# A change to a kernel

A Trainium2 kernel in raw Bass. Each change is traced through the code before it is run; then its result is given, and at the end why.

## The inputs

From the reference program:

~~~python
D_MODEL = 1024
BATCH = 1
SEQ = 256
DEPTH = 2
PLE_DIM = 256
ROPE_THETA = 500000.0
NORM_EPS = 1e-6
Q_BLOCK = 128
DA_HEADS = 4
DA_DQK = 64
DA_DV = 2 * DA_DQK
DA_ROT = DA_DQK // 4
SSD_HEADS = 8
SSD_HEADDIM = 64
SSD_DINNER = SSD_HEADS * SSD_HEADDIM
SSD_GROUPS = 2
SSD_DSTATE = 128
SSD_CONV = 4
SSD_CHUNK = 128
SSD_CONV_DIM = SSD_DINNER + 2 * SSD_GROUPS * SSD_DSTATE
GLA_HEADS = 4
GLA_DK = 64
GLA_DV = 128
GLA_GATE_RANK = 16
GLA_GATE_NORMALIZER = 16.0
GLA_CHUNK = 64
DA_WIDTH = DA_HEADS * DA_DV
GLA_WIDTH = GLA_HEADS * GLA_DV
MIX_WIDTH = DA_WIDTH + SSD_DINNER + GLA_WIDTH
D_FF = -(-8 * D_MODEL // (3 * 256)) * 256
IN_SIZES = (
    DA_HEADS * 2 * DA_DQK,
    DA_HEADS * 2 * DA_DQK,
    DA_WIDTH,
    SSD_DINNER,
    SSD_CONV_DIM,
    SSD_HEADS,
    GLA_HEADS * GLA_DK,
    GLA_HEADS * GLA_DK,
    GLA_WIDTH,
    GLA_WIDTH,
    GLA_GATE_RANK,
)
IN_COLS = sum(IN_SIZES)
IN_SPLITS = tuple(int(v) for v in np.cumsum(IN_SIZES)[:-1])
DEPTH_2 = 4
def setup_inputs(seed=0):
    out = dict(first_inputs(seed))
    for name, value in second_inputs(seed + 1).items():
        if name != "x":
            out[name + "_2"] = value
    return out
def setup_inputs(seed=0):
    import zlib
    import numpy as np
    out = dict(_drawn_inputs(seed))
    spreads = {}
    factors = {'da_q_norm': 5.793,
     'da_k_norm': 5.641,
     'da_lambda_q1': 4.074,
     'da_lambda_k2': 3.647,
     'da_sub_norm': 5.756,
     'ssd_conv_b': 2.928,
     'ssd_norm': 4.26,
     'gla_b_gate': 8.0,
     'gla_norm': 7.303,
     'ffn_norm': 3.312,
     'norm_gain_2': 7.431,
     'moba_qk_gain_2': 8.0,
     'swa_qk_gain_2': 8.0,
     'swa_sinks_2': 200.0}
    for name, (base, spread) in spreads.items():
        noise = np.random.default_rng([zlib.crc32(name.encode()), seed]).standard_normal(out[name].shape)
        drawn = base * np.exp(spread * noise) if base else spread * noise
        out[name] = __import__('jax').numpy.asarray(drawn.astype(out[name].dtype))
    for name, factor in factors.items():
        out[name] = (out[name] * factor).astype(out[name].dtype)
    return out
~~~

## The kernel

This version passes the check below. Parts that the changes do not touch are left out, as marked.

~~~python
import math
from contextlib import ExitStack
import numpy as np
import concourse.bass as bass
from concourse import mybir
F32 = mybir.dt.float32
F32R = mybir.dt.float32r
BF16 = mybir.dt.bfloat16
I32 = mybir.dt.int32
ALU = mybir.AluOpType
ACT = mybir.ActivationFunctionType
AX = mybir.AxisListType.X
P = 128
D = 1024
KT = D // P
S = 256
TT = S // P
FF = 2816
NF = FF // P
DEPTH = 2
DEPTH_2 = 4
EPS = 1e-6
BIG = 1.0e30
OFF_DA_Q, OFF_DA_K, OFF_DA_V = 0, 512, 1024
OFF_Z, OFF_X, OFF_B, OFF_C, OFF_DT = 1536, 2048, 2560, 2816, 3072
OFF_GQ, OFF_GK, OFF_GV, OFF_GG, OFF_LR = 3080, 3336, 3592, 4104, 4616
HEAD_SCALE = 64 ** -0.5
ADA_TILES = 6 * KT
TWO_PI_PARTS = (6.28125, 0.0019340515136718750, 1.2556659146e-06)
def constants():
# ... lines 31 to 37 left out
    def turn(half, width):
        m = np.zeros((P, P))
        for b in range(0, P, 64):
            for d in range(half):
                m[b + d + half, b + d] = -1.0
                m[b + d, b + d + half] = 1.0
        return m
# ... lines 45 to 50 left out
    keep = np.tile((np.arange(S) % 64 != 0) * 1.0, (P, 1))
# ... lines 52 to 60 left out
    at, cols = {}, 0
    for name, a in parts.items():
        at[name] = (cols, cols + a.shape[1])
        cols += a.shape[1]
    return np.concatenate([a.astype(np.float32) for a in parts.values()], 1), at
ATT_STEP = dict(v_copied=1, pv_done=1, y_ready=1, scores=2, qk_ready=1, y_high=1)
NORMED = dict(qk_sq=1, qk_ss=1, qk_rs=1, qk_n=1, qk_rot=1, negmax=2, exps=2)
KINDS = {
# ... lines 69 to 73 left out
SSD = dict.fromkeys("""ssd_z ssd_conv ssd_u ssd_ln ssd_da ssd_act ssd_cum ssd_cumc ssd_xtok ssd_cb ssd_xe ssd_st
                       ssd_m ssd_stc ssd_y ssd_yg ssd_sq ssd_ss ssd_rs ssd_yn""".split(), 1) | dict(ssd_dif=2, ssd_dec=2)
GLA = dict.fromkeys("""gla_lr gla_pgk gla_u gla_ls gla_scan gla_ked gla_e gla_ev gla_dec gla_kee gla_tr gla_kt gla_att
                       gla_attm gla_states gla_st gla_o gla_sq gla_ss gla_rs gla_yn""".split(), 1)
ADA_SLOTS = 4
ADA_BLOCK = ADA_SLOTS * P
ADA_BLOCKS = 6 * D // ADA_BLOCK
SLOT_MIX, SLOT_PLE, SLOT_ADA, SLOT_FF, SLOT_SMALL = 0, 2, 4, 8, 11
N_SLOTS = 15
PART_DOWN = 4
PART_LAST = 2
def split_index(what, f):
    if what == "down":
        return 3 * f + (4 if f < NF - 1 else 2) if isinstance(f, int) else 3 * f + 4
    if isinstance(f, int) and f == 0:
        return 0 if what == "gate" else 1
    return 3 * f - (1 if what == "gate" else 0)
def segments(att, n):
    if att != "swa":
        return [(0, 1, None, True, True, True), (1, n - 1, None, True, True, True), (n - 1, n, None, True, False, False)]
    half = n // 2
    return [(0, 1, 0, True, False, True), (1, half - 1, 0, False, False, True), (half - 1, half, 0, False, True, True),
            (half, half + 1, 1, True, False, True), (half + 1, n - 1, 1, False, False, True),
            (n - 1, n, 1, False, False, False)]
def schedule():
    phases, at = [], {}
    def phase(kind, counts, **more):
        phases.append((kind, dict(at), more))
        for k, v in counts.items():
            at[k] = at.get(k, 0) + v
    def slots(base, uses):
        return {f"slot{base + n}": u for n, u in enumerate(uses)}
    def split(uses):
        return {f"{k}{n}": u for n, u in enumerate(uses) for k in ("slot", "high", "unit_done")}
    def norm(split="", **more):
        counts = dict(squares=4, sumsq=1, rstd=1)
        if split != "ffn" or more["stack"] == 1:
            counts.update(h_ready=KT)
        if more["gain"][0] == "two":
            counts.update(h_scaled=KT)
        if split:
            counts.update(h_high=KT, h_parts=KT)
        if split == "ffn":
            counts.update(w_high=2, **slots(SLOT_FF, [1, 1]))
        phase("norm", counts, split=split, **more)
    def attention(kind, n, **more):
        counts = {k: v * n for k, v in KINDS[kind].items()}
        counts.update(split([n] * 4))
        if kind == "swa":
            counts.update(extra1=2, extra2=2, slot1=2, high1=2, unit_done1=2, slot2=2, v_copied=2)
        counts.update(high2=0, unit_done2=0)
        phase("att", counts, att=kind, n=n, **more)
    def add(**more):
        phase("add", dict(x_ready=4, tiles_done=3), **more)
    def ffn(ada=None, **more):
        counts = dict(silu_ready=NF, mid=NF, mid_high=NF, mid_ready=NF, up_done=NF, down_done=NF,
                      w_high=3 * NF - 2, **slots(SLOT_FF, [NF - 1, NF - 1, NF]))
        if ada is not None:
            counts.update(ada_sums=ADA_BLOCKS, ada_stored=ADA_BLOCKS, **slots(SLOT_ADA, [ADA_BLOCKS] * ADA_SLOTS))
        start = dict(at)
        phase("ffn", counts, ada=ada, **more)
        return start
    phase("setup", dict(x_ready=4))
    for l in range(DEPTH):
        norm(gain=("attn", l), split="att", att="da", layer=l)
        if l == 0:
            phase("setup_2", {})
        attention("da", 4, layer=l)
        for g in range(2):
            phase("ssd", dict(SSD, **slots(SLOT_MIX, [1] * 8), **slots(SLOT_SMALL, [1])), layer=l, g=g)
        for g in range(2):
            phase("gla", dict(GLA, **slots(SLOT_MIX, [1] * 8), **slots(SLOT_SMALL + 1, [1])), layer=l, g=g)
        add(gate=None, last=("slot7", 1))
        norm(gain=("ffn", l), split="ffn", layer=l, stack=1)
        ada_at = ffn(ada=l, layer=l, stack=1)
        add(gate=None, last=("down_done", 0))
        phase("ada_units", {}, ada=l, start=ada_at)
        phase("ple", dict(ple_t=1, ple_tc=1, ple_s=KT, ple_d=KT, x_ready=4,
                          **slots(SLOT_SMALL + 2, [4] * 2), **slots(SLOT_PLE, [4] * 2)), layer=l, start=ada_at)
        phase("ada_end", {}, ada=l, start=ada_at)
    ada_at = None
    for l in range(DEPTH_2):
        kind = ("sb", "moba", "swa")[l % 3]
        norm(gain=("two", l, 0), split="att", att=kind, layer=l)
        if ada_at:
            phase("ada_units", {}, ada=l + 1, start=ada_at)
        attention(kind, 8, layer=l)
        if ada_at:
            phase("ada_end", {}, ada=l + 1, start=ada_at)
        add(gate=(l, 2), last=("unit_done3", 0))
        norm(gain=("two", l, 1), split="ffn", layer=l, stack=2)
# ... lines 165 to 168 left out
        add(gate=(l, 5), last=("down_done", 0))
    phase("store", dict())
    return phases
def two_stacks(nc, a, table_dram, cols, out):
    phases = schedule()
    ctx = ExitStack()
    with ctx:
        ctx.enter_context(nc.allow_non_contiguous_dma(reason="small parameters"))
        def sb(name, shape, dt=F32):
            return ctx.enter_context(nc.sbuf_tensor(name, shape, dt))
        const = sb("const", [P, table_dram.shape[1]])
        xT = sb("xT", [P, KT, S])
        hT = sb("hT", [P, KT, S])
        sqT = sb("sqT", [P, KT, S])
# ... lines 183 to 252 left out
        acc = ctx.enter_context(nc.psum_tensor("acc", [P, KT, S], F32))
        bank = ctx.enter_context(nc.psum_tensor("bank", [P, 4, 512], F32))
        names = sorted({k for _, at, _ in phases for k in at if not k.startswith(("slot", "extra", "high", "unit_done"))})
        sem = {k: ctx.enter_context(nc.semaphore(k)) for k in names}
        slot_full = [ctx.enter_context(nc.semaphore(f"slot_full{n}")) for n in range(N_SLOTS)]
        slot_used = [ctx.enter_context(nc.semaphore(f"slot_used{n}")) for n in range(N_SLOTS)]
        slot_high = [ctx.enter_context(nc.semaphore(f"slot_high{n}")) for n in range(SLOT_FF)]
        unit_done = [ctx.enter_context(nc.semaphore(f"unit_done{n}")) for n in range(SLOT_FF)]
        loaded = ctx.enter_context(nc.semaphore("loaded"))
        x_loaded = ctx.enter_context(nc.semaphore("x_loaded"))
        p_loaded = ctx.enter_context(nc.semaphore("p_loaded"))
        consts_ready = ctx.enter_context(nc.semaphore("consts_ready"))
        params_turned = ctx.enter_context(nc.semaphore("params_turned"))
        params_ready = ctx.enter_context(nc.semaphore("params_ready"))
        x_turned = ctx.enter_context(nc.semaphore("x_turned"))
        rows_ready = ctx.enter_context(nc.semaphore("rows_ready"))
        small_ready = ctx.enter_context(nc.semaphore("small_ready"))
        small_exp = ctx.enter_context(nc.semaphore("small_exp"))
        cact_ready = ctx.enter_context(nc.semaphore("cact_ready"))
        rope_ready = ctx.enter_context(nc.semaphore("rope_ready"))
        reduced = ctx.enter_context(nc.semaphore("reduced"))
        stored = ctx.enter_context(nc.semaphore("stored"))
        def C(name, lo=0, hi=None):
            b, e = cols[name]
            return const[:, b + lo:(e if hi is None else b + hi)]
        def B(n, lo=0, hi=512):
            return bank[:, n, lo:hi]
        def per_head(ap, n):
            return ap.unsqueeze(2).broadcast_to([ap.shape[0], ap.shape[1], n])
        def per_tile(ap, n):
            return ap.unsqueeze(1).broadcast_to([ap.shape[0], n, ap.shape[1]])
        def gain_of(gain):
            if gain[0] == "attn":
                return pcol[:, 0, 8 * gain[1]:8 * gain[1] + 8]
            if gain[0] == "ffn":
                return pcol[:, 0, 16 + 8 * gain[1]:24 + 8 * gain[1]]
            return mod_gain[:, gain[1], gain[2], :]
        CONV_B, C_ROW, SSD_G = 96, 112, 120
        CONV_W, B_GATE, GLA_G, DA_SUB, DA_Q, DA_K, MOBA_G, SWA_G = 0, 64, 68, 70, 72, 74, 76, 78
        N_B = 80
        def qk_gains(kind, l):
            q, k = {"da": (DA_Q + l, DA_K + l), "moba": (MOBA_G, MOBA_G + 1), "swa": (SWA_G, SWA_G + 1)}[kind]
            return pcol[:, 1, q:q + 1], pcol[:, 1, k:k + 1]
        def rows(n, lo, hi):
            return prow[lo:hi, n, :]
        def over(ap, shape):
            return ap.unsqueeze(0).broadcast_to(shape)
        def twice(ap, rows_n):
            return ap.unsqueeze(1).broadcast_to([rows_n, 2, 64])
# ... lines 302 to 330 left out
        block = ctx.enter_context(nc.Block())
        @block.sync
        def _(sp):
            def unit(w, row_tiles, col, width=P):
                return w[0:row_tiles * P, bass.ds(col, width)].rearrange("(k p) c -> p k c", p=P)
            def mix_slot(n):
                return wslot[:, n, :].rearrange("p (k c) -> p k c", k=KT)
            def load(n, dst, src, uses):
                sp.wait_ge(slot_used[n], uses)
                sp.dma_start(dst, src).then_inc(slot_full[n], 16)
            def ada_unit(ada, n, col, need):
                src = a["ada_w_2"][ada][2 * P * n:2 * P * n + 2 * P, bass.ds(col, ADA_BLOCK)]
                load(SLOT_ADA + n, wslot[:, SLOT_ADA + n, :].rearrange("p (j c) -> p j c", j=2),
                     src.rearrange("(j p) c -> p j c", p=P), need)
            def att_weights(kind, l):
                if kind == "da":
                    return a["w_in"][l], a["w_out"][l], (OFF_DA_Q, OFF_DA_K, OFF_DA_V)
                return a[kind + "_w_in_2"][l // 3], a[kind + "_w_out_2"][l // 3], (0, D, D + P if kind == "swa" else 2 * D)
            def kv_load(w, n, kv, need):
                src = unit(w, KT, D + P * (n - 1) + 64 * kv, 64)
                sp.wait_ge(slot_used[n], need)
                for half in range(2):
                    sp.dma_start(mix_slot(n)[:, :, 64 * half:64 * half + 64], src).then_inc(slot_full[n], 16)
            def ffn_weights(ph):
                names = ("w_ffn_gate", "w_ffn_up", "w_ffn_down") if ph["stack"] == 1 else \
                    ("ffn_w_gate_2", "ffn_w_up_2", "ffn_w_down_2")
                return [a[n][ph["layer"]] for n in names]
# ... lines 358 to 417 left out
                    def two_steps(cols, rows, need, acol, aneed):
                        for b in range(2):
                            if cols[b] is not None:
                                load(g_s, mix_slot(g_s), unit(wg, KT, cols[b]), need[b])
                                load(u_s, mix_slot(u_s), unit(wu, KT, cols[b]), need[2 + b])
                            load(d_s, wslot[:, d_s, :], wd[bass.ds(rows[b], P), :], need[4 + b])
                            if ada is not None:
                                for n in range(2 * b, 2 * b + 2):
                                    ada_unit(ada, n, acol, aneed[n])
# ... lines 427 to 458 left out
        def _(pe):
            for n in range(N_SLOTS):
                pe.sem_inc(slot_used[n], 1)
            def wk(n, k):
                return wslot[:, n, P * k:P * k + P]
            def feature_tile(n, dst, uses, at=None):
                pe.wait_ge(slot_full[n], uses)
                for k in range(KT):
                    if at is not None:
                        pe.wait_ge(sem["h_ready"], at + k + 1)
                    mm = pe.matmul(dst, wk(n, k), hT[:, k, :], start=(k == 0), stop=(k == KT - 1))
                mm.then_inc(slot_used[n], 1)
                return mm
            def token_tiles(n, dst, uses):
                pe.wait_ge(slot_full[n], uses)
                for t in range(TT):
                    for k in range(KT):
                        mm = pe.matmul(dst(t), hT[:, k, P * t:P * t + P], wk(n, k), start=(k == 0), stop=(k == KT - 1))
                mm.then_inc(slot_used[n], 1)
            def three(dst, w, cols, hi, lo, start, stop):
                pe.matmul(dst, w_hi[:, w, cols], hi, start=start, stop=False, skip_group_check=True)
                pe.matmul(dst, w_hi[:, w, cols], lo, start=False, stop=False, skip_group_check=True)
                return pe.matmul(dst, w_lo[:, w, cols], hi, start=False, stop=stop, skip_group_check=True)
            def ada_sum(at, block):
                s = SLOT_ADA + ADA_SLOTS - 1
                pe.wait_ge(slot_used[s], at.get(f"slot{s}", 0) + block + 2)
                pe.wait_ge(consts_ready, 1)
                for m in range(ADA_SLOTS):
                    mm = pe.matmul(B(3, m, m + 1), ada_rows[:, P * m:P * m + P], C("ones", 0, 1), start=True, stop=True)
                mm.then_inc(sem["ada_sums"], 1)
            def k_cols(k):
                return slice(P * k, P * k + P)
            def split_tile(n, part, dst, ready, first=None):
                pe.wait_ge(slot_used[n], ready)
                for k in range(KT):
                    if first is not None:
                        pe.wait_ge(sem["h_parts"], first + k + 1)
                    mm = three(dst, part, k_cols(k), h_hi[:, k, :], h_lo[:, k, :], k == 0, k == KT - 1)
                mm.then_inc(unit_done[n], 1)
            def split_out(part, last=False):
                for m in range(KT):
                    mm = three(acc[:, m, :], part, k_cols(m), y_hi[:, 0:S], y_lo[:, 0:S], False, False)
                    tile_added(mm, m, last)
                return mm
            def clear_acc():
                for m in range(4):
                    pe.matmul(acc[:, 2 * m:2 * m + 2, :].rearrange("p m s -> p (m s)"), zero[0:1, 0:P], zero[0:1, :],
                              start=True, stop=False, skip_group_check=True)
            def tile_added(mm, m, last):
                if last and m in (1, 3, 5):
                    mm.then_inc(sem["tiles_done"], 1)
            def add_out(n, y, last=False):
                for m in range(KT):
                    mm = pe.matmul(acc[:, m, :], wk(n, m), y, start=False, stop=False, skip_group_check=True)
                    tile_added(mm, m, last)
                mm.then_inc(slot_used[n], 1)
            pe.wait_ge(consts_ready, 1)
            pe.wait_ge(x_loaded, 32)
            ident = C("ident")
            for m in range(KT):
                for t in range(TT):
                    mm = pe.transpose(acc[:, m, P * t:P * t + P], x_rows[:, t, P * m:P * m + P], ident)
            mm.then_inc(x_turned, 1)
            pe.wait_ge(loaded, 16 * len(loads))
# ... lines 523 to 525 left out
            def attention(ph, at):
# ... lines 527 to 530 left out
                def proj_qk(i, ki, fresh, first):
                    h = g("h_parts") - KT if first else None
                    split_tile(0, 0, B(0, 0, 256), g("slot0") + i + 2, h)
                    if fresh:
                        split_tile(1, 1, B(0, 256, 512), g("slot1") + ki + 2)
                def scores(i):
                    pe.wait_ge(sem["qk_ready"], g("qk_ready") + i + 1)
                    pe.wait_ge(consts_ready, 1)
                    for hh in range(2):
                        r = slice(64 * hh, 64 * hh + 64)
                        if att == "sb":
                            pe.matmul(bank[:, 2 + hh, 0:256], qk[r, 256:384], qk[r, 0:256], start=True, stop=True)
                            mm = pe.matmul(bank[:, 2 + hh, 256:384], qk[r, 384:512], qk[r, 128:256], start=True, stop=True)
                        else:
                            pe.matmul(bank[:, 2 + hh, 0:128], qk[r, 0:128], qk[r, 256:384], start=True, stop=True)
                            mm = pe.matmul(bank[:, 2 + hh, 128:384], qk[r, 128:256], qk[r, 256:512], start=True, stop=True)
                        mm.then_inc(sem["scores"], 1)
# ... lines 548 to 563 left out
                def values(i, vi):
                    heads = 1 if att == "da" else 2
                    width = P // heads
                    pe.wait_ge(sem["v_copied"], g("v_copied") + vi + 1)
                    pe.wait_ge(sem["pt_ready"], g("pt_ready") + heads * i + heads)
                    pe.wait_ge(consts_ready, 1)
                    for hh in range(heads):
                        c = slice(width * hh, width * hh + width)
                        pe.matmul(bank[c, y_bank, 0:256], v_sb[:, 0, c], pt[:, hh, 0:256], start=True, stop=False)
                        mm = pe.matmul(bank[c, y_bank, 128:256], v_sb[:, 1, c], pt[:, hh, 256:384], start=False, stop=True)
                    mm.then_inc(sem["pv_done"], 1)
                def proj_v(i, t):
                    if t == 0:
                        loads = 32 if att == "swa" else 16
                        pe.wait_ge(slot_full[2], 16 * (g("slot2") + g("extra2")) + loads * (i + 1))
                        if isinstance(i, int):
                            pe.wait_ge(sem["h_ready"], g("h_ready"))
                    for k in range(KT):
                        mm = pe.matmul(B(1, 256 + P * t, 384 + P * t), hT[:, k, P * t:P * t + P], wk(2, k),
                                       start=(k == 0), stop=(k == KT - 1))
                    if t == 1:
                        mm.then_inc(slot_used[2], 1)
                def norm_sums(i, width):
                    pe.wait_ge(sem["qk_sq"], g("qk_sq") + i + 1)
                    pe.matmul(B(2, 0, width), C("halves"), sq2[:, 0:width], start=True, stop=True).then_inc(sem["qk_ss"], 1)
                def out_sums(i):
                    pe.wait_ge(sem["y_sq"], g("y_sq") + i + 1)
                    pe.matmul(B(2, 0, 256), C("ones"), ysq[:, 0:256], start=True, stop=True).then_inc(sem["y_ss"], 1)
                def out(i, last=False):
                    pe.wait_ge(slot_used[3], g("slot3") + i + 2)
                    pe.wait_ge(sem["y_ready"], g("y_ready") + i + 1)
                    split_out(PART_DOWN, last).then_inc(unit_done[3], 1)
                def whole(i, prior, kv, fresh, new_kv, more):
                    ki = i if kv is None else kv
                    vi = prior if kv is None else kv - 1 if fresh else kv
# ... lines 599 to 639 left out
                values(last, 1 if att == "swa" else last)
                if att == "da":
                    pe.wait_ge(sem["pt_ready"], g("pt_ready") + n)
                    out_sums(last)
                out(last, att != "da")
            for kind, at, ph in phases:
                g = lambda k: at.get(k, 0)
                full = lambda n: 16 * (g(f"slot{n}") + g(f"extra{n}") + 1)
                if kind == "norm":
                    for k in range(KT):
                        if k % 2 == 0:
                            pe.wait_ge(sem["squares"], g("squares") + k // 2 + 1)
                        mm = pe.matmul(B(0, 0, 256), C("ones"), sqT[:, k, :], start=(k == 0), stop=(k == KT - 1))
                    mm.then_inc(sem["sumsq"], 1)
                    clear_acc()
                elif kind == "att":
                    attention(ph, at)
                elif kind == "ssd":
                    if ph["g"] == 0:
                        for n in range(2):
                            feature_tile(n, B(0, 256 * n, 256 * n + 256), full(n))
# ... lines 661 to 772 left out
                elif kind == "ffn":
                    ada = ph["ada"]
                    def up(f, b, first=False):
                        for n in range(2):
                            s = SLOT_FF + n
                            pe.wait_ge(slot_used[s], g(f"slot{s}") + f + 1)
                            for k in range(KT):
                                if first and n == 0:
                                    pe.wait_ge(sem["h_parts"], g("h_parts") - KT + k + 1)
                                mm = three(B(b, 256 * n, 256 * n + 256), 2 * b + n, slice(P * k, P * k + P),
                                           h_hi[:, k, :], h_lo[:, k, :], k == 0, k == KT - 1)
                        mm.then_inc(sem["up_done"], 1)
                    def down(f, b, part=PART_DOWN, last=False):
                        s = SLOT_FF + 2
                        pe.wait_ge(slot_used[s], g(f"slot{s}") + f + 2)
                        pe.wait_ge(sem["mid_ready"], g("mid_ready") + f + 1)
                        for m in range(KT):
                            mm = three(acc[:, m, :], part, slice(P * m, P * m + P), mid_hi[:, b, :], mid_lo[:, b, :],
                                       False, False)
                            tile_added(mm, m, last)
                        mm.then_inc(sem["down_done"], 1)
                    def two_chunks(i, block):
                        up(2 * i + 1, 1)
                        if block is not None and ada is not None:
                            ada_sum(at, block)
                        down(2 * i, 0)
                        up(2 * i + 2, 0)
                        down(2 * i + 1, 1)
# ... lines 801 to 811 left out
                elif kind == "ada_end":
                    if at.get("ple_d"):
                        pe.wait_ge(sem["ple_d"], at["ple_d"])
                    ada_sum(ph["start"], ADA_BLOCKS - 1)
                elif kind == "ple":
                    l = ph["layer"]
                    pe.wait_ge(p_loaded, 16 * (l + 1))
                    for kk in range(2):
                        for t in range(TT):
                            mm = pe.transpose(B(2, 256 * kk + P * t, 256 * kk + P * t + P), p_rows[:, t, P * kk:P * kk + P], ident)
                    mm.then_inc(sem["ple_t"], 1)
                    pe.wait_ge(sem["x_ready"], g("x_ready"))
                    pe.wait_ge(sem["ple_tc"], g("ple_tc") + 1)
                    def ple_tile(i, b, reused):
                        if reused:
                            pe.wait_ge(sem["ple_d"], 2 * i + (g("ple_d") + b - 1))
                        s = SLOT_PLE + b
                        pe.wait_ge(slot_full[s], 16 * (g(f"slot{s}") + i + 1))
# ... lines 830 to 839 left out
                    ple_tile(0, 0, False)
                    pe.wait_ge(sem["ada_stored"], ph["start"].get("ada_stored", 0) + ADA_BLOCKS - 1)
                    ple_tile(0, 1, False)
                    with pe.Fori(1, KT // 2) as i:
                        for b in range(2):
                            ple_tile(i, b, True)
                elif kind == "store":
                    pe.wait_ge(sem["x_ready"], g("x_ready"))
                    for t in range(TT):
                        for m in range(KT):
# ... lines 850 to 852 left out
        def _(act):
# ... lines 854 to 857 left out
            def copy(dst, src):
                return act.activation(dst, src, ACT.Copy)
            def inverse_root(dst, src, n):
                act.activation(dst, src, ACT.Ln, scale=1.0 / n, bias=epst[:, 0:1])
                act.drain()
                return act.activation(dst, dst, ACT.Exp, scale=-0.5)
            def log_one_plus_exp(tmp, src, scale=1.0):
                act.activation(tmp, src, ACT.Abs, scale=scale)
                act.drain()
                act.activation(tmp, tmp, ACT.Exp, scale=-1.0)
                act.drain()
                return act.activation(tmp, tmp, ACT.Ln, bias=1.0)
            def load_p(l):
                act.dma_start(p_rows[:, :, :], a["p"][l, 0].rearrange("(t p) d -> p t d", p=P)).then_inc(p_loaded, 16)
            LN_EXP = "natural_log_exp_and_others"
            act.wait_ge(x_turned, 1)
            load_p(0)
            def mix_high(n, part, loads):
                act.wait_ge(slot_full[n], loads)
                copy(w_hi[:, part, :], wslot[:, n, :]).then_inc(slot_high[n], 1)
            def unit_loads(at, att, n, i):
                return 16 * (at.get(f"slot{n}", 0) + at.get(f"extra{n}", 0)) + (32 if att == "swa" and n == 1 else 16) * (i + 1)
            def attention(ph, at):
# ... lines 881 to 883 left out
                heads = 1 if att == "da" else 2
                def whole(i, prior, kv, fresh, new_kv, more):
                    ki = i if kv is None else kv
                    width = 512 if fresh else 256
                    if i is not None:
# ... lines 889 to 892 left out
                        else:
                            act.activation(sq2[:, 0:width], B(0, 0, width), ACT.Square).then_inc(sem["qk_sq"], 1)
                    if prior is not None:
                        for hh in range(heads):
# ... lines 897 to 905 left out
                    if prior is not None:
                        act.wait_ge(sem["pv_done"], g("pv_done") + prior + 1)
                        if att == "da":
                            act.activation(ysq[:, 0:256], B(1, 0, 256), ACT.Square).then_inc(sem["y_sq"], 1)
                        else:
                            copy(y_hi[:, 0:256], B(3, 0, 256)).then_inc(sem["y_high"], 1)
# ... lines 912 to 950 left out
            def high(n, part, loads):
                act.wait_ge(slot_full[n], loads)
                copy(w_hi[:, part, :], wslot[:, n, :]).then_inc(sem["w_high"], 1)
            for kind, at, ph in phases:
                g = lambda k: at.get(k, 0)
                if kind == "norm":
                    act.preload_act_table_set(LN_EXP)
                    if ph["split"] == "att":
                        for n in range(2):
                            mix_high(n, n, unit_loads(at, ph["att"], n, 0))
                    if ph["split"] == "ffn":
                        for n in range(2):
                            high(SLOT_FF + n, n, 16 * (g(f"slot{SLOT_FF + n}") + 1))
                    for q in range(4):
                        act.wait_ge(sem["x_ready"], g("x_ready") - 3 + q)
                        act.activation(sqT[:, 2 * q:2 * q + 2, :], xT[:, 2 * q:2 * q + 2, :], ACT.Square)\
                           .then_inc(sem["squares"], 1)
                    act.wait_ge(sem["sumsq"], g("sumsq") + 1)
                    inverse_root(rs[:, :], B(0, 0, 256), D).then_inc(sem["rstd"], 1)
                    if ph["split"]:
                        gain = ph["gain"]
                        for k in range(KT):
                            if gain[0] == "two":
                                act.wait_ge(sem["h_scaled"], g("h_scaled") + k + 1)
                                c = 24 * gain[2] + k
                                ins = act.activation(h_hi[:, k, :], sqT[:, k, :], ACT.Identity, bias=mod[:, gain[1], c:c + 1])
                            else:
                                act.wait_ge(sem["h_ready"], g("h_ready") + k + 1)
# ... lines 979 to 992 left out
                elif kind == "ssd":
# ... lines 994 to 1012 left out
                    act.wait_ge(sem["ssd_yg"], g("ssd_yg") + 1)
                    act.activation(ysq[:, :], y_sb[:, :], ACT.Square).then_inc(sem["ssd_sq"], 1)
                    act.wait_ge(sem["ssd_ss"], g("ssd_ss") + 1)
                    inverse_root(rs[:, :], B(3, 0, 256), 256).then_inc(sem["ssd_rs"], 1)
# ... lines 1017 to 1036 left out
                elif kind == "ffn":
                    act.preload_act_table(ACT.Silu)
                    def step(f, b, more=True, first=False):
                        if more:
                            for n in range(2):
                                s = SLOT_FF + n
                                high(s, 2 * (1 - b) + n, 16 * (g(f"slot{s}") + f + 1))
                        act.wait_ge(sem["up_done"], g("up_done") + f + 1)
                        act.activation(silu_g[:, b, :], B(b, 0, 256), ACT.Silu).then_inc(sem["silu_ready"], 1)
                        if not first and more:
                            act.wait_ge(sem["down_done"], g("down_done") + f)
                        high(SLOT_FF + 2, PART_DOWN if more else PART_LAST, 16 * (g(f"slot{SLOT_FF + 2}") + f + 1))
                        act.wait_ge(sem["mid"], g("mid") + f + 1)
                        copy(mid_hi[:, b, :], mid[:, b, :]).then_inc(sem["mid_high"], 1)
# ... lines 1051 to 1057 left out
                elif kind == "ple":
                    act.wait_ge(sem["ple_t"], g("ple_t") + 1)
                    if ph["layer"] + 1 < DEPTH:
                        load_p(ph["layer"] + 1)
                    copy(qk[:, :], B(2)).then_inc(sem["ple_tc"], 1)
                    act.preload_act_table(ACT.Sigmoid)
                    with act.Fori(0, KT // 2) as i:
                        for b in range(2):
                            s = SLOT_PLE + b
                            act.wait_ge(slot_used[s], g(f"slot{s}") + i + 2)
                            act.activation(silu_g[:, b, :], B(2 * b, 0, 256), ACT.Sigmoid)\
                               .then_inc(sem["ple_s"], 1)
        @block.vector
        def _(dve):
            def stt(out, x, scalar, y, op0=ALU.mult, op1=ALU.mult):
                return dve.scalar_tensor_tensor(out=out, in0=x, scalar=scalar, in1=y, op0=op0, op1=op1)
            dve.memset(zero[:, :], 0.0)
            dve.memset(epst[:, :], EPS)
            dve.memset(attm[:, :, :], 0.0).then_inc(consts_ready, 1)
            dve.wait_ge(x_turned, 1)
            for q in range(4):
                dve.tensor_copy(xT[:, 2 * q:2 * q + 2, :], acc[:, 2 * q:2 * q + 2, :]).then_inc(sem["x_ready"], 1)
            dve.wait_ge(params_turned, 1)
            for n, r in enumerate((P, N_B, 96, 96)):
                last = dve.tensor_copy(pcol[:, n, 0:r], B(2, P * n, P * n + r))
            last.then_inc(params_ready, 1)
            dve.drain()
            def low_of(n, part, count):
                dve.wait_ge(slot_high[n], count)
                dve.tensor_tensor(w_lo[:, part, :], wslot[:, n, :], w_hi[:, part, :], ALU.subtract)\
                   .then_inc(slot_used[n], 1)
            def attention(ph, at):
# ... lines 1090 to 1125 left out
                def out_low(i):
                    dve.wait_ge(sem["y_high"], g("y_high") + i + 1)
                    dve.tensor_tensor(y_lo[:, 0:256], y_sb[:, 0:256] if att == "da" else B(3, 0, 256), y_hi[:, 0:256],
                                      ALU.subtract).then_inc(sem["y_ready"], 1)
                def end_da(i):
                    dve.wait_ge(sem["y_rs"], g("y_rs") + i + 1)
                    stt(y_sb[:, 0:256], B(1, 0, 256), da_gain[:, l:l + 1], rs[:, :]).then_inc(sem["y_whole"], 1)
                def whole(i, prior, kv, fresh, new_kv, more):
                    ki = i if kv is None else kv
                    sides = 2 if fresh else 1
                    width = 256 * sides
                    def next_low():
                        mix_low(0, 0, i + 1)
                        if new_kv:
                            mix_low(1, 1, ki + 1)
# ... lines 1141 to 1209 left out
            def ada_unit(at, ada, i, n, waits):
                s = SLOT_ADA + n
                for j in range(2):
                    k = 2 * n + j
                    dve.drain()
                    if j == 0:
                        dve.wait_ge(slot_full[s], 16 * (at.get(f"slot{s}", 0) + i + 1))
                    w, c = wslot[:, s, ADA_BLOCK * j:ADA_BLOCK * j + ADA_BLOCK], c_act[:, k:k + 1]
                    if k == 0:
                        last = dve.tensor_scalar(ada_part[:, :], w, c, None, ALU.mult)
                    else:
                        if k == KT - 1 and waits:
                            ada_store(at, ada, i - 1)
                        last = stt((ada_rows if k == KT - 1 else ada_part)[:, :], w, c, ada_part[:, :], ALU.mult, ALU.add)
                last.then_inc(slot_used[s], 1)
            def ada_store(at, ada, block):
                dve.wait_ge(sem["ada_sums"], at.get("ada_sums", 0) + block + 1)
                c = ADA_SLOTS * block
                dve.tensor_tensor(mod[:, ada, bass.ds(c, ADA_SLOTS)], B(3, 0, ADA_SLOTS),
                                  ada_bias[:, ada // 2, bass.ds(48 * (ada % 2) + c, ADA_SLOTS)], ALU.add)\
                   .then_inc(sem["ada_stored"], 1)
            def low(n, part, count):
                dve.wait_ge(sem["w_high"], count)
                dve.tensor_tensor(w_lo[:, part, :], wslot[:, n, :], w_hi[:, part, :], ALU.subtract).then_inc(slot_used[n], 1)
            for kind, at, ph in phases:
                g = lambda k: at.get(k, 0)
                if kind == "norm":
# ... lines 1237 to 1241 left out
                    if ph["split"] == "ffn":
                        for n in range(2):
                            low(SLOT_FF + n, n, g("w_high") + n + 1)
                    dve.wait_ge(sem["rstd"], g("rstd") + 1)
                    shifted = gain[0] == "two"
                    shift = lambda k: mod[:, gain[1], 24 * gain[2] + k:24 * gain[2] + k + 1]
                    def h_low(k):
                        dve.wait_ge(sem["h_high"], g("h_high") + k + 1)
                        if shifted:
                            ins = stt(h_lo[:, k, :], sqT[:, k, :], shift(k), h_hi[:, k, :], ALU.add, ALU.subtract)
                        else:
                            ins = dve.tensor_tensor(h_lo[:, k, :], hT[:, k, :], h_hi[:, k, :], ALU.subtract)
                        ins.then_inc(sem["h_parts"], 1)
# ... lines 1255 to 1260 left out
                    if shifted and ph["split"] == "att":
                        for k in range(KT):
                            dve.tensor_scalar(hT[:, k, :], sqT[:, k, :], shift(k), None, ALU.add).then_inc(sem["h_ready"], 1)
                elif kind == "setup_2":
                    dve.wait_ge(loaded, 16 * len(loads))
# ... lines 1266 to 1421 left out
                    dve.wait_ge(sem["gla_rs"], g("gla_rs") + 1)
                    two = lambda ap: ap.rearrange("p (a s) -> p a s", a=2)
                    stt(two(y_sb[:, :]), bank[:, 0:2, 256:512], pcol[:, 1, GLA_G + l:GLA_G + l + 1], two(rs2[:, :]))
                    dve.drain()
                    dve.tensor_tensor(two(y_sb[:, :]), two(y_sb[:, :]), silu_g[:, :, :], ALU.mult).then_inc(sem["gla_yn"], 1)
                elif kind == "add":
                    name, freed = ph["last"]
                    done = slot_used[int(name[4:])] if name[:4] == "slot" else \
                        unit_done[int(name[9:])] if name[:4] == "unit" else sem[name]
                    for q in range(4):
                        if q < 3:
                            dve.wait_ge(sem["tiles_done"], g("tiles_done") + q + 1)
                        else:
                            dve.wait_ge(done, g(name) + freed)
                        if ph["gate"] is None:
                            last = dve.tensor_tensor(xT[:, 2 * q:2 * q + 2, :], xT[:, 2 * q:2 * q + 2, :],
                                                     acc[:, 2 * q:2 * q + 2, :], ALU.add)
                        else:
                            l, part = ph["gate"]
                            for m in (2 * q, 2 * q + 1):
                                last = stt(xT[:, m, :], acc[:, m, :], mod[:, l, 8 * part + m:8 * part + m + 1], xT[:, m, :],
                                           ALU.mult, ALU.add)
                        last.then_inc(sem["x_ready"], 1)
                elif kind == "ffn":
                    ada = ph["ada"]
                    def step(f, b, i, more=True, waits=True):
                        count = g("w_high") - 1
                        if more:
                            for n, what in enumerate(("gate", "up")):
                                low(SLOT_FF + n, 2 * (1 - b) + n, count + split_index(what, f + 1))
                        dve.wait_ge(sem["silu_ready"], g("silu_ready") + f + 1)
# ... lines 1453 to 1478 left out
                elif kind == "ple":
                    with dve.Fori(0, KT // 2) as i:
                        for b in range(2):
                            s = SLOT_SMALL + 2 + b
                            dve.wait_ge(slot_used[s], g(f"slot{s}") + i + 2)
                            dve.wait_ge(sem["ple_s"], 2 * i + (g("ple_s") + b + 1))
                            dve.tensor_tensor(sqT[:, bass.ds(2 * i + b, 1), :], silu_g[:, b:b + 1, :], bank[:, 2 * b + 1:2 * b + 2, 0:256],
                                              ALU.mult).then_inc(sem["ple_d"], 1)
                    dve.drain()
                    for q in range(4):
                        dve.tensor_tensor(xT[:, 2 * q:2 * q + 2, :], xT[:, 2 * q:2 * q + 2, :], sqT[:, 2 * q:2 * q + 2, :],
                                          ALU.add).then_inc(sem["x_ready"], 1)
                elif kind == "store":
                    dve.wait_ge(x_turned, 2)
                    for t in range(TT):
                        last = dve.tensor_copy(x_rows[:, t, :], acc[:, 4 * t:4 * t + 4, :].rearrange("p m s -> p (m s)"))
                    last.then_inc(rows_ready, 1)
_INS = """x p positions attn_norm w_in da_q_norm da_k_norm da_lambda_q1 da_lambda_k1 da_lambda_q2 da_lambda_k2
da_sub_norm ssd_conv_w ssd_conv_b ssd_dt_bias ssd_a_log ssd_d ssd_norm gla_w_gate2 gla_b_gate gla_norm w_out ffn_norm
w_ffn_gate w_ffn_up w_ffn_down ple_w_proj ple_w_gate c_2 ada_w_2 ada_b_2 norm_gain_2 ffn_w_gate_2 ffn_w_up_2
ffn_w_down_2 sb_w_in_2 sb_w_out_2 moba_w_in_2 moba_qk_gain_2 moba_w_out_2 swa_w_in_2 swa_qk_gain_2 swa_sinks_2
swa_w_out_2""".split()
def kernel(**inputs):
# ... lines 1502 to 1507 left out
    for name in _INS:
        v = _np.ascontiguousarray(inputs[name])
        arrays[f"in_{name}_dram"] = v
        aps[name] = nc.dram_tensor(f"in_{name}_dram", v.shape, _mybir.dt.from_np(v.dtype), kind="ExternalInput").ap()
    table, cols = constants()
    table_dram = nc.inline_tensor(table, "table").ap()
    out = nc.dram_tensor("out_0_dram", (1, S, D), _mybir.dt.float32, kind="ExternalOutput").ap()
# ... lines 1515 to 1518 left out
~~~

## The check

Each version is built for the chip and then run in the instruction-level simulator with its race detector on. The run must end, and the outputs must be finite and agree with the reference within bounds. A version can fail by a data race, a semaphore race, a deadlock, NaN or inf, wrong values, a read of memory that it has not written, or a refusal by the build. The simulator fills memory that was never written with NaN and refuses most reads of bytes that still belong to an earlier tile. The race detector takes semaphore waits and drains, with what follows from them, as order. Queue order serves between TensorE's matmuls and transposes, except in the row-tile case below; on another engine it does not order a compute instruction's write after an earlier compute instruction's read, whatever the distance. It also counts as data races, when nothing orders them, two engines on one PSUM bank and 32-partition quadrant, reads included; two matmuls from different row tiles of one tiling mode into one bank and quadrant; and two Pool instructions in which different Q7 cores both read or both write the same 16 partitions, the cores being counted from each operand's start partition. A wait on an engine's compute instruction covers its earlier compute instructions. Most reads of SBUF or PSUM bytes last written under another tensor's name are refused, padding included.

## Change 1, to the kernel above

~~~diff
--- before.py
+++ after.py
@@ -82,6 +82,7 @@
 N_SLOTS = 15
 PART_DOWN = 4
 PART_LAST = 2
+TILE_GROUPS = ((0, 2), (2, 4), (4, 6), (6, 7), (7, 8))
 def split_index(what, f):
     if what == "down":
         return 3 * f + (4 if f < NF - 1 else 2) if isinstance(f, int) else 3 * f + 4
@@ -106,7 +107,7 @@
     def split(uses):
         return {f"{k}{n}": u for n, u in enumerate(uses) for k in ("slot", "high", "unit_done")}
     def norm(split="", **more):
-        counts = dict(squares=4, sumsq=1, rstd=1)
+        counts = dict(squares=5, sq_pairs=2, sq_added=1, sumsq=1, rstd=1)
         if split != "ffn" or more["stack"] == 1:
             counts.update(h_ready=KT)
         if more["gain"][0] == "two":
@@ -124,7 +125,7 @@
         counts.update(high2=0, unit_done2=0)
         phase("att", counts, att=kind, n=n, **more)
     def add(**more):
-        phase("add", dict(x_ready=4, tiles_done=3), **more)
+        phase("add", dict(x_ready=5, tiles_done=4), **more)
     def ffn(ada=None, **more):
         counts = dict(silu_ready=NF, mid=NF, mid_high=NF, mid_ready=NF, up_done=NF, down_done=NF,
                       w_high=3 * NF - 2, **slots(SLOT_FF, [NF - 1, NF - 1, NF]))
@@ -133,7 +134,7 @@
         start = dict(at)
         phase("ffn", counts, ada=ada, **more)
         return start
-    phase("setup", dict(x_ready=4))
+    phase("setup", dict(x_ready=5))
     for l in range(DEPTH):
         norm(gain=("attn", l), split="att", att="da", layer=l)
         if l == 0:
@@ -148,7 +149,7 @@
         ada_at = ffn(ada=l, layer=l, stack=1)
         add(gate=None, last=("down_done", 0))
         phase("ada_units", {}, ada=l, start=ada_at)
-        phase("ple", dict(ple_t=1, ple_tc=1, ple_s=KT, ple_d=KT, x_ready=4,
+        phase("ple", dict(ple_t=1, ple_tc=1, ple_s=KT, ple_d=KT, x_ready=5,
                           **slots(SLOT_SMALL + 2, [4] * 2), **slots(SLOT_PLE, [4] * 2)), layer=l, start=ada_at)
         phase("ada_end", {}, ada=l, start=ada_at)
     ada_at = None
@@ -505,7 +506,7 @@
                     pe.matmul(acc[:, 2 * m:2 * m + 2, :].rearrange("p m s -> p (m s)"), zero[0:1, 0:P], zero[0:1, :],
                               start=True, stop=False, skip_group_check=True)
             def tile_added(mm, m, last):
-                if last and m in (1, 3, 5):
+                if last and m in (1, 3, 5, 6):
                     mm.then_inc(sem["tiles_done"], 1)
             def add_out(n, y, last=False):
                 for m in range(KT):
@@ -646,9 +647,10 @@
                 g = lambda k: at.get(k, 0)
                 full = lambda n: 16 * (g(f"slot{n}") + g(f"extra{n}") + 1)
                 if kind == "norm":
-                    for k in range(KT):
-                        if k % 2 == 0:
-                            pe.wait_ge(sem["squares"], g("squares") + k // 2 + 1)
+                    pe.wait_ge(sem["sq_added"], g("sq_added") + 1)
+                    for k in (0, 4, 5, 6, 7):
+                        if k in (4, 6, 7):
+                            pe.wait_ge(sem["squares"], g("squares") + {4: 3, 6: 4, 7: 5}[k])
                         mm = pe.matmul(B(0, 0, 256), C("ones"), sqT[:, k, :], start=(k == 0), stop=(k == KT - 1))
                     mm.then_inc(sem["sumsq"], 1)
                     clear_acc()
@@ -961,10 +963,9 @@
                     if ph["split"] == "ffn":
                         for n in range(2):
                             high(SLOT_FF + n, n, 16 * (g(f"slot{SLOT_FF + n}") + 1))
-                    for q in range(4):
-                        act.wait_ge(sem["x_ready"], g("x_ready") - 3 + q)
-                        act.activation(sqT[:, 2 * q:2 * q + 2, :], xT[:, 2 * q:2 * q + 2, :], ACT.Square)\
-                           .then_inc(sem["squares"], 1)
+                    for q, (lo, hi) in enumerate(TILE_GROUPS):
+                        act.wait_ge(sem["x_ready"], g("x_ready") - 4 + q)
+                        act.activation(sqT[:, lo:hi, :], xT[:, lo:hi, :], ACT.Square).then_inc(sem["squares"], 1)
                     act.wait_ge(sem["sumsq"], g("sumsq") + 1)
                     inverse_root(rs[:, :], B(0, 0, 256), D).then_inc(sem["rstd"], 1)
                     if ph["split"]:
@@ -1067,6 +1068,17 @@
                             act.wait_ge(slot_used[s], g(f"slot{s}") + i + 2)
                             act.activation(silu_g[:, b, :], B(2 * b, 0, 256), ACT.Sigmoid)\
                                .then_inc(sem["ple_s"], 1)
+        @block.gpsimd
+        def _(pool):
+            for kind, at, _ in phases:
+                if kind == "norm":
+                    squares, added = at.get("squares", 0), at.get("sq_pairs", 0)
+                    for q in range(2):
+                        pool.wait_ge(sem["squares"], squares + q + 1)
+                        pool.tensor_tensor(sqT[:, 2 * q, :], sqT[:, 2 * q, :], sqT[:, 2 * q + 1, :], ALU.add)\
+                            .then_inc(sem["sq_pairs"], 1)
+                    pool.wait_ge(sem["sq_pairs"], added + 2)
+                    pool.tensor_tensor(sqT[:, 0, :], sqT[:, 0, :], sqT[:, 2, :], ALU.add).then_inc(sem["sq_added"], 1)
         @block.vector
         def _(dve):
             def stt(out, x, scalar, y, op0=ALU.mult, op1=ALU.mult):
@@ -1075,8 +1087,8 @@
             dve.memset(epst[:, :], EPS)
             dve.memset(attm[:, :, :], 0.0).then_inc(consts_ready, 1)
             dve.wait_ge(x_turned, 1)
-            for q in range(4):
-                dve.tensor_copy(xT[:, 2 * q:2 * q + 2, :], acc[:, 2 * q:2 * q + 2, :]).then_inc(sem["x_ready"], 1)
+            for lo, hi in TILE_GROUPS:
+                dve.tensor_copy(xT[:, lo:hi, :], acc[:, lo:hi, :]).then_inc(sem["x_ready"], 1)
             dve.wait_ge(params_turned, 1)
             for n, r in enumerate((P, N_B, 96, 96)):
                 last = dve.tensor_copy(pcol[:, n, 0:r], B(2, P * n, P * n + r))
@@ -1428,17 +1440,16 @@
                     name, freed = ph["last"]
                     done = slot_used[int(name[4:])] if name[:4] == "slot" else \
                         unit_done[int(name[9:])] if name[:4] == "unit" else sem[name]
-                    for q in range(4):
-                        if q < 3:
+                    for q, (lo, hi) in enumerate(TILE_GROUPS):
+                        if q < 4:
                             dve.wait_ge(sem["tiles_done"], g("tiles_done") + q + 1)
                         else:
                             dve.wait_ge(done, g(name) + freed)
                         if ph["gate"] is None:
-                            last = dve.tensor_tensor(xT[:, 2 * q:2 * q + 2, :], xT[:, 2 * q:2 * q + 2, :],
-                                                     acc[:, 2 * q:2 * q + 2, :], ALU.add)
+                            last = dve.tensor_tensor(xT[:, lo:hi, :], xT[:, lo:hi, :], acc[:, lo:hi, :], ALU.add)
                         else:
                             l, part = ph["gate"]
-                            for m in (2 * q, 2 * q + 1):
+                            for m in range(lo, hi):
                                 last = stt(xT[:, m, :], acc[:, m, :], mod[:, l, 8 * part + m:8 * part + m + 1], xT[:, m, :],
                                            ALU.mult, ALU.add)
                         last.then_inc(sem["x_ready"], 1)
@@ -1485,8 +1496,8 @@
                             dve.tensor_tensor(sqT[:, bass.ds(2 * i + b, 1), :], silu_g[:, b:b + 1, :], bank[:, 2 * b + 1:2 * b + 2, 0:256],
                                               ALU.mult).then_inc(sem["ple_d"], 1)
                     dve.drain()
-                    for q in range(4):
-                        dve.tensor_tensor(xT[:, 2 * q:2 * q + 2, :], xT[:, 2 * q:2 * q + 2, :], sqT[:, 2 * q:2 * q + 2, :],
+                    for lo, hi in TILE_GROUPS:
+                        dve.tensor_tensor(xT[:, lo:hi, :], xT[:, lo:hi, :], sqT[:, lo:hi, :],
                                           ALU.add).then_inc(sem["x_ready"], 1)
                 elif kind == "store":
                     dve.wait_ge(x_turned, 2)
~~~

### Trace

1. The diff, hunk by hunk.
 - `TILE_GROUPS` is new: slices 0-2, 2-4, 4-6, 6-7, 7-8 of the eight feature tiles.
 - `norm` counts: `squares` 4 to 5, and new semaphores `sq_pairs` (2) and `sq_added` (1).
 - `add` counts: `x_ready` 4 to 5, `tiles_done` 3 to 4. The `setup` and `ple` phases: `x_ready` 4 to 5.
 - PE `tile_added`: increments at m in (1, 3, 5, 6).
 - PE norm: sums tiles 0, 4, 5, 6, 7 of `sqT` into `B(0, 0, 256)`, gated by `sq_added` and `squares`.
 - ACT norm: five squares, with waits from `x_ready - 4`.
 - New Pool block: `sqT` tile 0 += tile 1, tile 2 += tile 3, then tile 0 += tile 2.
 - DVE setup, `add` and `ple`: five groups over `xT`, `acc` and `sqT`.

2. Semaphore totals of the new counts. Setup increments `x_ready` once per group, five times. `add` does `last.then_inc(sem["x_ready"], 1)` in five passes, and `ple` does so five times as well. In a norm, `g("x_ready") - 4 + q` for q = 0..4 after setup (g = 5) gives waits at 1, 2, 3, 4, 5. After a further phase g = 10 gives 6..10. `squares` rises by five per norm, matching the count 5. `store` and `ple` wait for the whole of `g("x_ready")`. The totals agree.

3. Do the new semaphores exist? `names` collects the keys of every phase's `at`. After the first norm, `at` holds `sq_pairs` and `sq_added`, so later phases carry them, and neither name begins with an excluded prefix. Both are allocated; a missing-key failure is ruled out.

4. The Pool block. First norm: it waits `squares` 1, adds tile 1 into tile 0, then waits `squares` 2 and adds tile 3 into tile 2. It then waits `sq_pairs >= 2` before reading tiles 0 and 2. The Trainium skill's GPSIMD reference warns that consecutive Pool instructions are no barrier between the Q7 cores; all three start at partition 0 over all 128, so each core keeps its own partitions, and `pool.wait_ge(sem["sq_pairs"], added + 2)` also orders the read after the writes. All operands are in `sqT`, an SBUF tensor declared `F32`, so Pool never touches PSUM here. The output equals `in0` exactly, an in-place elementwise add. The first two Pool adds touch disjoint tiles (0, 1 and 2, 3). Legal and ordered.

5. PE norm values. `sq_added` at g + 1 means tile 0 holds the sum of squares 0..3. Tiles 4 and 5 are covered by `squares` g + 3, tile 6 by g + 4 and tile 7 by g + 5. The accumulation starts at k = 0 and stops at k = 7, so each square enters once. Fp32 addition in another order is a rounding matter only.

6. Could `sqT` be rewritten while Pool is still reading it? Its next writer in a norm comes after `rstd`: ACT reaches that after `sumsq`, PE reaches `sumsq` after `sq_added`, and a wait on Pool's last add covers its earlier ones. ACT's own squares write tiles that Pool has not begun, because Pool waits on `squares` first. In the following norm, ACT waits on later `x_ready` values, which come after work that depends on this norm. The chain `sq_added`, `sumsq`, `rstd` closes the question.

7. Setup and `ple` on DVE. In setup `dve.wait_ge(x_turned, 1)` precedes all five copies, and PE's last transpose carries that increment, so all of `acc` is complete. `clear_acc` in the first norm follows the wait on `squares` g + 5, which follows the fifth `x_ready`, so PE does not rewrite `acc` under the copies. In `ple` the drain before the loop stays and the operands are SBUF. Splitting the last pair changes nothing there.

8. The PSUM layout behind `add`. `acc` is `[P, KT, S]` in F32: one tile m is 256 x 4 = 1024 bytes per partition, so two tiles fill one 2 KiB bank. `clear_acc` confirms the pairing by treating `2 * m:2 * m + 2` as one 512-column output. Tiles 0-1, 2-3, 4-5 and 6-7 each share a bank. The old groups ended at m = 1, 3, 5 and 7, exactly bank ends. The new boundary between 6 and 7 falls inside a bank.

9. Is DVE's read of tile 6 separated from PE's write of tile 7? Consider the last `add_out` before the first `add`. PE issues for m = 5 `pe.matmul(acc[:, 5, :], ...)` with the third increment of `tiles_done`, then for m = 6 with the fourth, then for m = 7 with no `tiles_done` increment; only `mm.then_inc(slot_used[n], 1)` marks m = 7 complete. DVE at q = 3 runs `dve.wait_ge(sem["tiles_done"], g("tiles_done") + 4)` and then reads `acc[:, 6:7, :]`. The wait on `slot_used` comes only at q = 4. Nothing makes PE hold m = 7 until DVE has read tile 6, and nothing makes DVE wait for m = 7.

10. The pair is therefore unordered: PE writes `acc[:, 7, :]` and DVE reads `acc[:, 6, :]`, in one bank and on all 128 partitions, hence in all four quadrants. The bytes are disjoint, but the Trainium skill's PSUM page states that a TensorE write with a VectorE read on the same bank and quadrant collides even at disjoint columns, and that the guard must go by bank. The check counts such a pair as a data race. Could timing hide it? DVE still has the third group to finish after m = 5, but that is no order: the detector takes only waits and drains.

11. The same holds in the other adds. In `split_out` and `down`, tile 7 takes three matmuls through `three(...)` after the increment for m = 6, while the gated branch reads `acc[:, 6, :]` with `stt`. Each add with `last` set meets the fault. Earlier groups stay clean: after m = 1, PE writes tile 2 in the next bank while DVE reads tiles 0-1.

12. Does anything fail earlier? The lines that call `add_out` with `last` in the gla phase, and parts of `whole` and `step`, are left out. The printed `tile_added` supplies four increments per closing pass against the new count of 4, so DVE gets through its waits and no hang appears. The first norm and setup came out clean in steps 2 to 7.

13. Weighing: the bank shared by tiles 6 and 7 lacks an order between PE and DVE in every add phase, on every schedule, and it is first met at the end of layer 0's mixers. No other fault was found. The forecast is a data race reported as a PSUM bank conflict between PE's tile 7 matmul and DVE's read of tile 6.

Verdict before the run: it fails with a data race (chance of passing: 4 in 100).

### Result

The version failed with a data race.

~~~text
PsumBankConflict: PSUM bank conflict (core 0): DVE READ(acc) and the earlier PE WRITE(acc) both use PSUM bank 3, partitions 0-31, and nothing orders them: the earlier instruction is PE instruction #883 and engine DVE is only synchronized with PE instructions through #882.
Prior Instruction I-2152 :  PE Matmult out=[dt.float32@acc_set+1792:[[2048, 128], [1, 256]]] in=[dt.float32@y_sb_set+256:[[512, 128], [1, 256]], dt.float32@wslot_set+8064:[[11264, 128], [1, 128]]] start_tensor_calc=False stop_tensor_calc=False tile_size=(128, 128) tile_position=(0, 0)  update:S[slot_used7]++1
Current Instruction I-10707 : DVE TensorTensor wait:S[tiles_done]>=4 out=[dt.float32@xT_set+1536:[[2048, 128], [1, 256]]] in=[dt.float32@xT_set+1536:[[2048, 128], [1, 256]], dt.float32@acc_set+1536:[[2048, 128], [1, 256]]] op=AluOpType.add  update:S[x_ready]++1
~~~

## Trying a fix

Step 9 found it: PE #883 writes `acc` offset 1792, tile 7; DVE reads offset 1536, tile 6, after `tiles_done` 4, which covers #882. Both lie in bank 3. The first read there needs the wait on `done`; the squares can keep five groups.

~~~diff
--- before.py
+++ after.py
@@ -126,5 +126,5 @@
         phase("att", counts, att=kind, n=n, **more)
     def add(**more):
-        phase("add", dict(x_ready=5, tiles_done=4), **more)
+        phase("add", dict(x_ready=5, tiles_done=3), **more)
     def ffn(ada=None, **more):
         counts = dict(silu_ready=NF, mid=NF, mid_high=NF, mid_ready=NF, up_done=NF, down_done=NF,
@@ -507,5 +507,5 @@
                               start=True, stop=False, skip_group_check=True)
             def tile_added(mm, m, last):
-                if last and m in (1, 3, 5, 6):
+                if last and m in (1, 3, 5):
                     mm.then_inc(sem["tiles_done"], 1)
             def add_out(n, y, last=False):
@@ -1442,7 +1442,7 @@
                         unit_done[int(name[9:])] if name[:4] == "unit" else sem[name]
                     for q, (lo, hi) in enumerate(TILE_GROUPS):
-                        if q < 4:
+                        if q < 3:
                             dve.wait_ge(sem["tiles_done"], g("tiles_done") + q + 1)
-                        else:
+                        elif q == 3:
                             dve.wait_ge(done, g(name) + freed)
                         if ph["gate"] is None:
~~~

The wait on `done` at q = 3 covers PE's matmul for tile 7, so DVE first touches bank 3 after PE's last write there; q = 4 follows under the same wait. Three increments match the count 3 and the waits at q = 0 to 2. `x_ready` and `squares` stay at five. `clear_acc` still follows the fifth square. The main risk is a fault in left-out norm lines or in the new Pool work in later phases, which the early race hid. Chance of passing: 88 in 100.

The patched version passed the check.

The pass confirms the repair as a whole: one wait on `done` orders both reads in the shared bank after PE's last write, and the Pool sums and five-group counts hold in the simulator; the patched version was not run on a chip. It cures the fault. It gives up only the early release of tile 6 in `add`; the setup and `ple` splits stay. No printed place still needs mending.

## Why change 1 failed

The deciding rule is in the Trainium skill's PSUM page: two engines on one bank and quadrant need an order, even at disjoint columns. Before the change every group ended on a bank end, and the last group waited on `done`. A chip would be harmed where the accesses overlap in time: the page reports `PSUM_COLLISION` and mostly wrong read data for a TensorE write against a VectorE read.

The trace in hindsight. The forecast of a data race was right. Steps 8 to 10 decided it and hold. Step 12 noted that the gla lines calling `add_out` with `last` are left out; the message confirms that a pass incrementing `tiles_done` and ending on `slot_used7` exists. The Pool sums and the new counts of `squares`, `sq_pairs`, `sq_added` and `x_ready` are borne out in the simulator by the patched version, which keeps them; only `tiles_done` goes back to 3. Step 11's conflict in the gated adds was not seen in a run, since the first add stopped the failing one.

To carry over. When a change releases PSUM results to another engine in smaller pieces, compute each piece's bytes against the 2 KiB bank, and check that every matmul into that bank on the same quadrants is ordered before or after the read, not only the matmuls that write the tile being read.
